# A change to a kernel

A Trainium2 kernel in Tile. Each change is traced through the code before it is run; then its result is given, and at the end why.

## The inputs

From the reference program:

~~~python
D_MODEL = 1024
BATCH = 1
SEQ = 512
DEPTH = 2
MIX_WIDTH = D_MODEL
POOL_WIDTH = MIX_WIDTH // 4
POOL_WINDOWS = (2, 4, 8, 16)
POOL_GROUPS = len(POOL_WINDOWS)
POOL_GROUP_DIM = POOL_WIDTH // POOL_GROUPS
HEAD_DIM = 64
ATTN_WIDTH = MIX_WIDTH - POOL_WIDTH
N_HEADS = ATTN_WIDTH // HEAD_DIM
DILATED_PATTERNS = ((128, 1), (512, 4), (2048, 16))
ROPE_THETA = 500000.0
ROPE_DIM = HEAD_DIM // 4
D_FF = 2816
IN_PROJ_WIDTH = POOL_WIDTH + 3 * ATTN_WIDTH
NORM_EPS = 1e-6
MASK_VALUE = -1e30
DEPTH_2 = 1
D_MIX = D_MODEL
D_A = D_MIX // 2
D_B = D_MIX - D_A
H_A = D_A // HEAD_DIM
H_B = D_B // HEAD_DIM
N_KV = 2
GQA = H_B // N_KV
D_KV = N_KV * HEAD_DIM
CHUNK = 128
CMP_BLOCK = 32
CMP_STRIDE = 16
CMP_HIDDEN = 256
SEL_BLOCK = 64
N_SELECT = 16
WINDOW = 512
Q_BLOCK = 128
N_GATES = 3
D_IN = 2 * D_A + D_B + 6 * D_KV + N_GATES * H_B
D_FF_2 = int(math.ceil(8 * D_MODEL / 3 / 256)) * 256
EPS = 1e-6
NEG = -1e30
FORCE = 1e4
_first_inputs = second_inputs
def setup_inputs(seed=0):
    out = dict(first_inputs(seed))
    for name, value in second_inputs(seed + 1).items():
        if name != "x":
            out[name + "_2"] = value
    return out
def setup_inputs(seed=0):
    import zlib
    import numpy as np
    out = dict(_drawn_inputs(seed))
    spreads = {}
    factors = {}
    for name, (base, spread) in spreads.items():
        noise = np.random.default_rng([zlib.crc32(name.encode()), seed]).standard_normal(out[name].shape)
        drawn = base * np.exp(spread * noise) if base else spread * noise
        out[name] = __import__('jax').numpy.asarray(drawn.astype(out[name].dtype))
    for name, factor in factors.items():
        out[name] = (out[name] * factor).astype(out[name].dtype)
    return out
~~~

## The kernel

This version passes the check below. Parts that the changes do not touch are left out, as marked.

~~~python
# ... lines 1 to 3 stand in the diff
F32 = mybir.dt.float32
F32R = mybir.dt.float32r
I32 = mybir.dt.int32
AF = mybir.ActivationFunctionType
ALU = mybir.AluOpType
AX = mybir.AxisListType
P = 128
S = 512
D = 1024
KC = D // P
# ... lines 14 to 19 stand in the diff
GAINS = (
    ("ffn1_norm", 0), ("ffn1_norm", 1), ("mix_norm", 0), ("mix_norm", 1),
    ("ffn2_norm", 0), ("ffn2_norm", 1), ("final_norm", None), ("norm_mix_w_2", 0),
    ("norm_ffn_w_2", 0), ("final_norm_w_2", None),
)
G_FFN1, G_MIX, G_FFN2, G_FIN, G_MIX2, G_FFN3, G_FIN2, G_AB, G_PROD = 0, 2, 4, 6, 7, 8, 9, 10, 11
# ... lines 26 to 37 left out
def constants():
    c = np.zeros((P, C_N), np.float32)
    p = np.arange(P)
    c[:, C_ID : C_ID + P] = np.eye(P)
    d = np.abs(p[:, None] - (np.arange(896)[None] - 384))
    m = (d <= 64).astype(int) + ((d % 4 == 0) & (d <= 256)) + (d % 16 == 0)
    c[:, C_BIAS : C_BIAS + 896] = np.where(m > 0, -np.log(np.maximum(m, 1)), -NEG)
    c[:, C_CAUS + 384 : C_CAUS + 512] = np.where(p[None] <= p[:, None], 0.0, -NEG)
    t = np.arange(S).reshape(TC, P).T[:, :, None]
    n = np.arange(32)
    c[:, C_CMP : C_CMP + 128] = np.where((16 * n + 31 <= t) & (n < 31), 0.0, -NEG).reshape(P, 128)
    c[:, C_ROWOK : C_ROWOK + 4] = (t[:, :, 0] >= 31)
    c[:, C_TRIL : C_TRIL + P] = p[:, None] <= p[None]
    for ch in range(2):
        for half in range(2):
            w = 2 << (2 * ch + half)
            rows = slice(64 * half, 64 * half + 64)
            pos = np.arange(S)
            cnt = np.minimum(pos + w - 1 - w // 2, S - 1) - np.maximum(pos - w // 2, 0) + 1
            ratio = w / cnt
            c[rows, C_EDGE + 16 * ch : C_EDGE + 16 * ch + 8] = ratio[:8]
            c[rows, C_EDGE + 16 * ch + 8 : C_EDGE + 16 * ch + 16] = ratio[-8:]
            c[rows, C_INVW + ch] = 1.0 / w
    c[:, C_FREQ : C_FREQ + 8] = np.float32(500000.0) ** (-np.arange(0, 16, 2, dtype=np.float32) / np.float32(16))
# ... lines 62 to 75 stand in the diff
            yield _u(w, k0, 4, c0, 256)
# ... lines 77 to 83 stand in the diff
        q, k, v = (w[:, 256 + 768 * j : 1024 + 768 * j] for j in range(3))
        yield from wide_units(q[:, :512])
        yield from wide_units(k[:, :512])
        yield _u(w, 0, 8, 0, P)
        yield _u(w, 0, 8, P, P)
        yield from wide_units(v[:, :512])
        for m in (q, k, v):
            yield _u(m, 0, 4, 512, 256)
            yield _u(m, 4, 4, 512, 256)
        yield from out_units(i["w_out"][l])
        yield from ffn_units(i["ffn2_w_gate"][l], i["ffn2_w_up"][l], i["ffn2_w_down"][l])
    w = i["w_in_2"][0]
    q = _by_kv(w[:, 1024:1536])
    for j in range(4):
        yield _u(q, 0, 8, j * P, P)
    for c0 in (1536, 1664, 1792, 2048):
        yield _u(w, 0, 8, c0, P)
    v = np.concatenate([w[:, 1920:2048], w[:, 2176:2328]], 1)
    for k0, nk in ((0, 3), (3, 3), (6, 2)):
        yield _u(v, k0, nk, 0, 280)
    for n in "kv":
        for k0 in range(0, 16, 4):
            yield _u(i[f"cmp_{n}_w1_2"][0], k0, 4, 0, 256)
    for c0 in (512, 768, 0, 256):
        yield _u(w, 0, 4, c0, 256)
        yield _u(w, 4, 4, c0, 256)
# ... lines 110 to 115 stand in the diff
    arrays = {}
    arrays["xT"] = i["x"][0].T.reshape(KC, P, S).transpose(1, 0, 2)
    arrays["pos"] = i["positions"][0].reshape(TC, P).T
    arrays["consts"] = constants()
    g = [np.asarray(i[n] if l is None else i[n][l]).reshape(KC, P).T for n, l in GAINS]
    a, b = i["out_norm_a_w_2"][0].reshape(4, P).T, _by_kv(i["out_norm_b_w_2"][0][None])[0].reshape(4, P).T
    arrays["gains"] = np.stack(g + [np.concatenate([a, b], 1)], 1)
    z = [i[f"cmp_pos_{n}_2"][0].reshape(16, 2, HD).transpose(1, 2, 0).reshape(P, 16) for n in "kv"]
    arrays["cmp_pos"] = np.stack(z, 1)
    z = [i[f"cmp_{n}_w2_2"][0].reshape(2, P, HD).transpose(1, 0, 2) for n in "kv"]
    arrays["cmp_w2"] = np.stack([np.concatenate([w, w], 2) for w in z], 1)
    arrays["ws"] = i["gmlp_ws_2"][0].transpose(2, 0, 1)
# ... lines 128 to 134 stand in the diff
    arrays["w"] = w
# ... lines 136 to 156 stand in the diff
        x = [keep.tile([P, S], F32, name=f"x{c}") for c in range(KC)]
        consts = keep.tile([P, C_KEEP], F32, name="consts")
        gains = keep.tile([P, NG * KC], F32, name="gains")
        ones = keep.tile([P, 1], F32, name="ones")
        G.memset(ones, 1.0)
        warm = keep.tile([P, 1], F32, name="warm")
        cos = keep.tile([P, TC, 8], F32, name="cos")
        sin = keep.tile([P, TC, 2, 8], F32, name="sin")
        ACT.activation(warm, ones, AF.Silu)
        nc.sync.dma_start(gains[:, : G_PROD * KC], A["gains"].rearrange("p a b -> p (a b)"))
# ... lines 167 to 203 stand in the diff
            PE.matmul(o, w[1], xx[0], start=False, stop=stop)
        def cut(hl, *ix):
            return hl[0][ix], hl[1][ix]
        pair = {}
        sums = {}
        def pair_tile(c):
            return (
                keep.tile([P, S], F32R, name=f"yh{c}", tag=f"yh{c}"),
                keep.tile([P, S], F32R, name=f"yl{c}", tag=f"yl{c}"),
            )
# ... lines 214 to 224 stand in the diff
            split_to(new_pair(c), src, g)
        def split_to(dst, src, g):
            h, l = dst
            ACT.activation(h, src, AF.Copy, scale=g)
            V.scalar_tensor_tensor(l, src, g, h.bitcast(F32), op0=ALU.mult, op1=ALU.subtract)
        def square(src, first, eng=G, on_vector=False):
            if first:
                sums["s"] = small.tile([P, S], F32, name="ss", tag="ss", bufs=1)
                ACT.activation(sums["s"], src, AF.Square)
            else:
                sq = small.tile([P, S], F32, name="sq", tag="sq", bufs=2)
                if on_vector:
                    V.tensor_mul(sq, src, src)
                else:
                    ACT.activation(sq, src, AF.Square)
                eng.tensor_add(sums["s"], sums["s"], sq)
        def rsqrt(r, v):
            n = r.shape[1]
            it = small.tile([P, 8], I32, name="rsi", tag="rsi")
            t = small.tile([P, 8], F32, name="rst", tag="rst")
            it, t = it[:, :n], t[:, :n]
            V.tensor_scalar(it, v.bitcast(I32), 1, None, op0=ALU.logical_shift_right)
            V.tensor_scalar(r.bitcast(I32), it, -1, 0x5F3759DF, op0=ALU.mult, op1=ALU.add)
            for _ in range(3):
                V.tensor_mul(t, r, r)
                V.scalar_tensor_tensor(t, t, -0.5, v, op0=ALU.mult, op1=ALU.mult)
                V.scalar_tensor_tensor(r, t, 1.5, r, op0=ALU.add, op1=ALU.mult)
        def row_factor(s, n, name):
            o = tbank("tst")
            for i in range(TC):
                PE.matmul(o[:, i : i + 1], s[:, i * P : (i + 1) * P], ones, start=True, stop=True)
            v = small.tile([P, TC], F32, name="rv", tag="rv")
            V.tensor_scalar(v, o[:, :TC], 1.0 / n, EPS, op0=ALU.mult, op1=ALU.add)
            r = small.tile([P, TC], F32, name=name, tag="rfac", bufs=6)
            rsqrt(r, v)
            return r
        def spread_out(r):
            o = tbank("tbc")
            for i in range(TC):
                PE.transpose(o[:, i * P : (i + 1) * P], r[:, i : i + 1].to_broadcast([P, P]), ident)
            return o
        def spread(r, b=None):
            o = spread_out(r)
            if b is None:
                b = small.tile([P, S], F32, name="rbc", tag="rbc", bufs=1)
            ACT.copy(b, o)
            return b
        def two_first(n_mid, mid=None, late=None):
            u = [unit(), unit()]
            o = [bank(), bank()]
            def mm(j, k):
                mm3(o[j], cut(u[j], slice(None), slice(k * P, (k + 1) * P)), pair[k], k == 0, k == KC - 1)
            for k in range(KC - 1):
                mm(0, k)
            got = mid() if mid else None
            for k in range(KC - 1):
                mm(1, k)
            got2 = late(got) if late else got
            mm(0, KC - 1)
            mm(1, KC - 1)
            return o, got2
        def one():
            u = unit()
            o = bank()
# ... lines 289 to 328 stand in the diff
            for k0 in range(0, KC, kper):
                u = unit()
                for k in range(k0, min(k0 + kper, KC)):
                    c0 = (k - k0) * ncol
                    for t in range(TC):
                        tok = slice(t * P, (t + 1) * P)
                        mm3(o[t][:, :ncol], cut(pair[k], slice(None), tok),
                            cut(u, slice(None), slice(c0, c0 + ncol)), k == 0, k == KC - 1)
                if k0 == 0 and after_first:
                    got = after_first()
                if between:
                    between()
            return (o, got) if after_first else o
        rope = {}
        def rope_tables():
            with tc.tile_pool(name="rope", bufs=1) as pool:
                pi = pool.tile([P, TC], I32, name="pi")
                nc.sync.dma_start(pi, A["pos"])
                pf = pool.tile([P, TC], F32, name="pf")
                V.tensor_copy(pf, pi)
                ang = pool.tile([P, TC, 8], F32, name="ang")
                V.tensor_tensor(ang, pf.unsqueeze(2).to_broadcast([P, TC, 8]),
                                consts[:, C_FREQ : C_FREQ + 8].unsqueeze(1).to_broadcast([P, TC, 8]), op=ALU.mult)
                n = pool.tile([P, TC, 8], F32, name="n")
                two_pi = 2 * np.pi
                rest, cw = two_pi, []
                for bits in (9, 10, 11):
                    e = 2.0 ** (bits - 1 - np.floor(np.log2(rest)))
                    cw.append(np.floor(rest * e) / e)
                    rest -= cw[-1]
                cw.append(float(np.float32(rest)))
                def reduce(a, unit_, shift):
                    V.tensor_scalar(n, a, float(1 / (two_pi * unit_)), shift, op0=ALU.mult, op1=ALU.add)
                    V.tensor_scalar(n, n, 12582912.0, None, op0=ALU.add)
                    V.tensor_scalar(n, n, -12582912.0, None, op0=ALU.add)
                    for c in cw:
                        V.scalar_tensor_tensor(a, n, float(-c * unit_), a, op0=ALU.mult, op1=ALU.add)
                reduce(ang, 1024.0, 0.0)
                angc = pool.tile([P, TC, 8], F32, name="angc")
                V.tensor_copy(angc, ang)
                reduce(ang, 1.0, 0.0)
                reduce(angc, 1.0, 0.25)
                V.tensor_scalar(angc, angc, float(np.pi / 2), None, op0=ALU.add)
                top = float(np.nextafter(np.float32(np.pi), np.float32(0)))
                for t in (ang, angc):
                    V.tensor_scalar(t, t, top, -top, op0=ALU.min, op1=ALU.max)
                ACT.activation(cos, angc, AF.Sin)
                ACT.activation(sin[:, :, 1, :], ang, AF.Sin)
                V.tensor_scalar(sin[:, :, 0, :], sin[:, :, 1, :], -1.0, None, op0=ALU.mult)
                rope["cos"], rope["sin"] = cos, sin
# ... lines 379 to 385 left out
        def fill_k(k, src, copy=V.tensor_copy):
# ... lines 387 to 417 left out
        def narrow(xn, evac):
            us = [unit(), unit()]
# ... lines 420 to 433 left out
        def mix(l, nxt):
            with tc.tile_pool(name="mix", bufs=2) as pool:
# ... lines 436 to 442 left out
                def stage(w, o, t, r):
# ... lines 444 to 447 left out
                    b = pool.tile([P, 8, 2, 8], F32, name="rb", tag="rb", bufs=1)[:, :n]
                    cs = rope["cos"][:, t, :].unsqueeze(1).to_broadcast([P, n, 8])
                    sn = rope["sin"][:, t]
                    x1, x2 = v[:, :, 0:8], v[:, :, 8:16]
# ... lines 452 to 470 left out
                    pw = small.tile([P, S], F32, name="sq", tag="sq", bufs=2)[:, : 2 * P].rearrange("p (a b) -> p a b", a=2)
# ... lines 472 to 483 left out
                def pool_sums(vp, ch):
                    acc, got = vp, []
                    lo, hi = 0, 544
                    for w in (1, 2, 4, 8)[: 4 if ch else 2]:
                        b = work("win")
                        before, after = (1, 0) if w == 1 else (w // 2, w // 2)
# ... lines 490 to 521 left out
                    def f():
                        for _ in range(next(n)):
                            turn(st, [(nm, next(left))])
# ... lines 525 to 527 left out
                rb = spread(r)
# ... lines 529 to 536 left out
                def beside():
                    def staged(rr, st):
                        def evac(t, o):
                            w = pool.tile([P, 256], F32, name="st4", tag="st4", bufs=4)
                            st.append(stage(w, o, t, rr))
                        return evac
# ... lines 543 to 545 left out
                    for nm, rr in (("q", rq), ("k", r), ("v", None)):
                        st = []
                        for n, piece in enumerate(narrow(xn, staged(rr, st) if rr is not None else evac_v)):
                            if n == TURN and last:
                                turn(*last)
                            yield
                        last = st, [(nm, 4), (nm, 5)]
                    for ch in range(2):
                        h, lo = new_pair(ch)
                        ACT.activation(h, yp[ch], AF.Copy)
                        V.tensor_sub(lo, yp[ch], h.bitcast(F32))
                    pair[2], pair[3] = early[0], early[1]
                    yield from out_part(0, first)
                def first(d, o):
                    V.tensor_add(x[d], o, x[d])
                def second(d, o):
# ... lines 562 to 568 stand in the diff
                prob, pt, outp, den = {}, {}, {}, {}
                def qk_step(t):
                    h, i = divmod(t, TC)
                    pr, half = divmod(h, 2)
                    o = bank()
                    scores(o, qk["q", pr], qk["k", pr], half, slice(i * P, (i + 1) * P), slice(None))
                    return o
                def exp_step(t, o):
# ... lines 577 to 579 left out
                    V.tensor_tensor_reduce(p[:, :S], o, bias[:, b0 : b0 + S], 1.0, 3e38, ALU.add, ALU.min, st[:, 0:1])
                    ACT.activation(p[:, :S], p[:, :S], AF.Exp, bias=st[:, 0:1], scale=-1.0, accum_out=st[:, 2:3])
                    prob[t] = (p, st)
                def norm_step(t):
                    p, st = prob[t]
                    V.reciprocal(st[:, 3:4], st[:, 2:3])
                    G.tensor_scalar(p[:, :S], p[:, :S], st[:, 3:4], 1.0, op0=ALU.mult, op1=ALU.mult)
                def turn_step(t):
                    h, j = divmod(t, TC)
                    o = tbank()
                    for i in range(TC):
                        PE.transpose(o[:, i * P : (i + 1) * P], prob[h * TC + i][0][:, j * P : (j + 1) * P], ident)
                    hh = pool.tile([P, S], F32R, name="pth", tag="pth", bufs=2)
                    ACT.activation(hh, o, AF.Copy)
# ... lines 594 to 598 left out
                def pv_step(t):
                    h, j = divmod(t, TC)
                    pr, half = divmod(h, 2)
# ... lines 602 to 607 left out
                    if j == TC - 1:
# ... lines 609 to 611 left out
                        join(y, o, half, small.tile([P, S], F32, name="sq", tag="sq", bufs=2))
                        if half:
                            if pr < 2:
                                early[pr] = [pool.tile([P, S], F32R, name="qk", tag="qk", bufs=28) for _ in range(2)]
                            else:
                                new_pair(2 + pr)
                            hh, ll = early[pr] if pr < 2 else pair[2 + pr]
                            ACT.activation(hh, y, AF.Copy)
                            (V if pr == 5 else G).tensor_sub(ll, y, hh.bitcast(F32))
                NS = NH * TC
                side, early, xn = beside(), {}, dict(pair)
                for t in range(NS + LP):
# ... lines 624 to 632 left out
                        exp_step(t, sc)
                    if 0 <= t - LT < NS:
                        low_step(t - LT, *turned)
                    for _ in range(2 if t < 20 else 1 + (t % 3 == 0)):
# ... lines 637 to 644 stand in the diff
                    return cm.tile([P, S], F32, name=name, tag="work", bufs=8)
                def hilo(name, shape, p=pool):
                    return p.tile(shape, F32R, name=name + "h", bufs=1), p.tile(shape, F32R, name=name + "l", bufs=1)
                def parts_of(name, n, shape):
                    return [pool.tile(shape, F32R, name=f"{name}{j}", bufs=1) for j in range(n)]
# ... lines 650 to 654 left out
                gate = pool.tile([P, P], F32, name="gate", bufs=1)[:, : TC * 24].rearrange("p (a b) -> p a b", a=TC)
# ... lines 656 to 658 left out
                nc.sync.dma_start(gateb, A["gate_b"])
                nc.sync.dma_start(caus, A["consts"][:, C_CAUS : C_CAUS + S])
                nc.sync.dma_start(cmpb, A["consts"][:, C_CMP : C_CMP + P].rearrange("p (a b) -> p a b", a=TC))
                def scaled(o, r, scale=1.0):
                    w = work("fm")
                    V.scalar_tensor_tensor(w, o, scale, r, op0=ALU.mult, op1=ALU.mult)
                    return w
                c0 = float(np.sqrt(2 / np.pi))
                c1 = float(np.sqrt(8 * 0.044715 * c0))
                def gelu(dst, o, r, rc, q):
                    h = pool.tile([P, 256], F32, name="gh", tag="gh", bufs=2)[: o.shape[0]]
                    ACT.activation(h, o, AF.Copy, scale=r)
                    ACT.activation(q, o, AF.Square, scale=rc)
# ... lines 672 to 677 left out
                    r = small.tile([P, TC], F32, name="rf", tag="rfac", bufs=6)
# ... lines 679 to 683 left out
                def both(_):
                    r1 = row_factor(sums["s"], D, "rf")
                    tot = work("s2")
                    for c in range(KC):
                        sq = work("q2") if c else tot
# ... lines 689 to 692 left out
                with tc.tile_pool(name="cm", bufs=1) as cm:
# ... lines 694 to 706 left out
                    rb = spread(rho)
# ... lines 708 to 715 left out
                    for j in range(2):
                        ws = work("ws")
# ... lines 718 to 766 left out
                    def hidden_t(h):
# ... lines 768 to 771 left out
                        src = o[:, 0:128].rearrange("p (c n) -> p c n", c=2)[:, :, 0:62]
# ... lines 773 to 784 left out
                with tc.tile_pool(name="at", bufs=2) as at:
# ... lines 786 to 789 left out
                    def place(t):
                        hk, i = divmod(t, TC)
                        h, kind = divmod(hk, 2)
                        pr, half = divmod(h, 2)
                        return pr, half, KINDS[kind], TC - 1 - i if h else i
                    def qk_step(t):
                        pr, half, kind, i = place(t)
# ... lines 797 to 808 left out
                    def norm_step(t):
                        pr, half, kind, i = place(t)
# ... lines 811 to 830 left out
                    def pv_step(t):
                        pr, half, kind, j = place(t)
# ... lines 833 to 853 left out
                            join(y, o, half, small.tile([P, S], F32, name="sq", tag="sq", bufs=2))
# ... lines 855 to 878 left out
                    def cmp_turn(pr, half):
                        p, _ = cmp_p.pop((pr, half))
# ... lines 881 to 888 left out
                    def compressed():
# ... lines 890 to 895 left out
                        for g, rows in enumerate((TOP, BOT)):
                            src = o[:, 31 * g : 31 * g + 31]
# ... lines 898 to 914 left out
                    def beside():
                        def half_of(name, done=None):
                            h = at.tile([P, TC, 256], F32, name=name, tag="uv", bufs=3)
                            def evac(t, o):
                                q = at.tile([P, 256], F32, name="gq", tag="gq")
                                gelu(h[:, t, :], o[:, :256], rhalf[:, t : t + 1], rcube[:, t : t + 1], q)
                                if done:
                                    done(t, h)
                            yield h
                            yield from narrow(xn, evac)
                        def square_sum(acc):
                            def f(t, h):
                                sq = small.tile([P, S], F32, name="sq", tag="sq")
                                ACT.activation(sq[:, :256], h[:, t, :], AF.Square, accum_out=acc[:, t : t + 1])
# ... lines 929 to 958 left out
                        def gated(j):
                            for h0 in (4 * j, 4 * j + 2):
                                o = bank("sv")
                                for h in (h0, h0 + 1):
                                    oo = o[:, (h - h0) * 256 : (h - h0 + 1) * 256]
                                    mm3(oo, cut(wss, slice(None), h), tuple(w[:, h].rearrange("p c d -> p (c d)") for w in vs), True, True)
                                    oo = oo.rearrange("p (c d) -> p c d", d=HD)
# ... lines 966 to 986 left out
                    def step(t):
# ... lines 988 to 999 left out
                        if t < NS:
                            pr, half = divmod(t // 8, 2)
# ... lines 1002 to 1004 left out
                            if t % 8 == (5 if early_ else 1):
                                cmp_scores(pr, half)
                            if t % 8 == (6 if early_ else 3):
                                cmp_norm(pr, half)
                            if t == 8:
                                cmp_turn(0, 0)
                            if t % 8 == 5 and not early_:
                                cmp_turn(pr, half)
# ... lines 1013 to 1018 left out
                        add_scaled(d, o, fac["a"])
                    def second(d, o):
                        if d == 0:
                            fac["b"] = spread(row_factor(sums["s"], 512, "rf"))
# ... lines 1023 to 1029 stand in the diff
                        step(t)
                        for _ in range(1 + (t % 3 > 0)):
                            next(side, None)
                    state["spare"] = 0
# ... lines 1034 to 1072 stand in the diff
    import concourse.bacc as bacc
    import concourse.tile as tile
    from concourse.bass_utils import run_bass_kernel_spmd
    i = {n: np.asarray(a) for n, a in inputs.items()}
# ... lines 1077 to 1083 stand in the diff
    r = run_bass_kernel_spmd(nc, [{f"in_{n}": a for n, a in arrays.items()}], core_ids=[0])
    y = r.results[0]["out_0"]
    return np.ascontiguousarray(y.transpose(2, 1, 0).reshape(1, S, D))
~~~

## The check

Each version is built for the chip and then run in the instruction-level simulator with its race detector on. The run must end, and the outputs must be finite and agree with the reference within bounds. A version can fail by a data race, a semaphore race, a deadlock, NaN or inf, wrong values, a read of memory that it has not written, or a refusal by the build. The simulator fills memory that was never written with NaN and refuses most reads of bytes that still belong to an earlier tile. Tile gives a tile its slot at its first write; tiles of one tag take their slots in the order in which the code first writes them, while other ready work may be reordered; a deadlock over slots is found when the kernel is built.

## Change 1, to the kernel above

~~~diff
--- before.py
+++ after.py
@@ -1,3 +1,4 @@
+from contextlib import contextmanager
 import numpy as np
 import concourse.bass as bass
 from concourse import mybir
@@ -14,6 +15,7 @@
 FF = 2816
 NF = FF // P
 TC = S // P
+HALF = S // 2
 HD = 64
 EPS = 1e-6
 NEG = -1e30
@@ -62,14 +64,31 @@
     return c
 def _u(w, k0, nk, c0, nc):
     return w[k0 * P : (k0 + nk) * P, c0 : c0 + nc].reshape(nk, P, nc).transpose(1, 0, 2).reshape(P, nk * nc)
-DOWN = ((0, 8), (8, 8), (16, 6))
+PRODUCTS = ("W11", "S1", "S2", "W12", "S3", "S4", "W22")
+BLOCKS = {"W11": ((0, 0),), "S1": ((1, 0), (1, 1)), "W12": ((0, 1),)}
+PHASES = ((0, 1), (2, 3, 4), (5, 6, 7), (8, 9, 10))
+D_ORDER = (0, 4, 1, 5, 2, 6, 3, 7)
+def ffn_plan():
+    for ph, pairs in enumerate(PHASES):
+        todo = [(ph, p, n) for p in pairs for n in PRODUCTS]
+        ds = [(ph - 1, d) for d in D_ORDER] if ph else []
+        for i, t in enumerate(todo):
+            yield t
+            for j, d in enumerate(ds):
+                if (j + 1) * len(todo) // len(ds) == i + 1:
+                    yield d
+    for d in D_ORDER:
+        yield len(PHASES) - 1, d
 def ffn_units(wg, wu, wd):
-    for f in range(NF):
-        yield _u(wg, 0, 8, f * P, P)
-        yield _u(wu, 0, 8, f * P, P)
-    for d in range(KC):
-        for k0, nk in DOWN:
-            yield _u(wd, k0, nk, d * P, P)
+    for t in ffn_plan():
+        if len(t) == 2:
+            pairs = PHASES[t[0]]
+            yield "D", [_u(wd, 2 * pairs[0], 2 * len(pairs), t[1] * P, P)]
+        else:
+            yield t[2], [
+                np.concatenate([_u(w, 4 * j, 4, (2 * t[1] + i) * P, P) for w in (wg, wu)], 1)
+                for i, j in BLOCKS.get(t[2], ())
+            ]
 def out_units(w):
     for k0 in (0, 4):
         for c0 in range(0, D, 256):
@@ -77,7 +96,7 @@
 def wide_units(w):
     for k in range(0, 8, 2):
         yield _u(w, k, 2, 0, 512)
-def units(i):
+def stages(i):
     for l in range(2):
         yield from ffn_units(i["ffn1_w_gate"][l], i["ffn1_w_up"][l], i["ffn1_w_down"][l])
         w = i["w_in"][l]
@@ -110,6 +129,9 @@
     wo = i["w_o_2"][0]
     yield from out_units(np.concatenate([wo[:512], _by_kv(wo[512:].T).T]))
     yield from ffn_units(i["w_gate_2"][0], i["w_up_2"][0], i["w_down_2"][0])
+def units(i):
+    for u in stages(i):
+        yield u if isinstance(u, tuple) else ("u", [u])
 def _by_kv(w):
     return w.reshape(-1, 2, 4, HD).transpose(0, 2, 1, 3).reshape(-1, 512)
 def kernel_arrays(i):
@@ -128,7 +150,7 @@
     arrays["bs"] = i["gmlp_bs_2"][0].T
     arrays["gnorm"] = np.broadcast_to(i["gmlp_norm_w_2"][0], (P, 512))
     arrays["gate_b"] = np.broadcast_to(i["gate_b_2"][0], (P, 24))
-    us = list(units(i))
+    us = [a for _, group in units(i) for a in group]
     w = np.zeros((len(us), P, 1024), np.float32)
     for j, u in enumerate(us):
         w[j, :, : u.shape[1]] = u
@@ -136,21 +158,22 @@
     arrays["pool_w"] = i["pool_w"].reshape(2, 2, P, HD).transpose(2, 0, 1, 3)
     arrays["pool_s"] = i["pool_scale"].reshape(2, 2, P).transpose(2, 0, 1)
     return {n: np.ascontiguousarray(a) for n, a in arrays.items()}
-def tile_blocks(tc, A, out, phases=("all",)):
+def tile_blocks(tc, A, out):
     nc = tc.nc
     V, ACT, G, PE = nc.vector, nc.scalar, nc.gpsimd, nc.tensor
-    def on(ph):
-        return "all" in phases or ph in phases
     with (
         tc.tile_pool(name="keep", bufs=1) as keep,
         tc.tile_pool(name="wraw", bufs=3) as wraw,
         tc.tile_pool(name="wspl", bufs=3) as wspl,
         tc.tile_pool(name="small", bufs=2) as small,
-        tc.tile_pool(name="ps", bufs=6, space=bass.MemoryType.PSUM) as ps,
+        tc.tile_pool(name="ps", bufs=2, space=bass.MemoryType.PSUM) as ps,
         tc.tile_pool(name="pst", bufs=2, space=bass.MemoryType.PSUM) as pst,
     ):
+        def xbank(j, name):
+            return ps.tile([P, S], F32, name=name, tag=f"x{j}")
         def bank(name="mm"):
-            return ps.tile([P, S], F32, name=name, tag="mm")
+            state["bank"] = (state["bank"] + 1) % 3
+            return xbank(state["bank"], name)
         def tbank(name="tp"):
             return pst.tile([P, S], F32, name=name, tag="tp")
         keep.tile([P, 96], F32, name="pad")
@@ -167,37 +190,127 @@
         ident = consts[:, C_ID : C_ID + P]
         def gain(i, c):
             return gains[:, i * KC + c : i * KC + c + 1]
-        NU = A["w"].shape[0]
-        LOAD, SPLIT = 3, 2
-        raws, parts = {}, {}
-        state = {"next": 0, "dma": 0, "split": 0, "spare": 0}
-        width = A["widths"]
-        def load_unit(j):
-            n = width[j]
-            t = wraw.tile([P, 1024], F32, name="wr", tag="wr")
-            nc.sync.dma_start(t[:, :n], A["w"][j, :, :n])
-            raws[j] = t
-        def split_unit(j):
-            n = width[j]
-            r = raws.pop(j)
+        PLAN, SPLIT = A["plan"], 2
+        first_load = [0]
+        for _, ws in PLAN:
+            first_load.append(first_load[-1] + len(ws))
+        widths = [w for _, ws in PLAN for w in ws]
+        owner = [(j, k) for j, (_, ws) in enumerate(PLAN) for k in range(len(ws))]
+        HOMES = {"wr": 3, "wq": 3, "wd": 3}
+        raws, parts, made, open_ = {}, {}, {}, {h: [] for h in HOMES}
+        state = {"next": 0, "dma": 0, "add": 0, "split": 0, "spare": 0, "bank": 0, "pair": 0, "ffn": None}
+        def home(m):
+            j, _ = owner[m]
+            name = PLAN[j][0]
+            if name == "u":
+                return "wr"
+            if name in ("D", "W12"):
+                return "wd"
+            return "wq" if homes_of[j] % 2 else "wr"
+        homes_of, n = {}, 0
+        for j, (name, _) in enumerate(PLAN):
+            if name == "u":
+                n = 0
+            elif name == "W11":
+                n += 1
+            homes_of[j] = n - 1
+        def load_unit():
+            m = state["dma"]
+            h = home(m)
+            if len(open_[h]) >= HOMES[h] or (h != "wr" and state["ffn"] is None):
+                return False
+            n = widths[m]
+            pool = wraw if h == "wr" else state["ffn"]
+            t = pool.tile([P, 1024], F32, name=h, tag=h, bufs=HOMES[h])
+            nc.sync.dma_start(t[:, :n], A["w"][m, :, :n])
+            raws[m] = t
+            open_[h].append(m)
+            state["dma"] += 1
+            return True
+        def done(m):
+            raws.pop(m)
+            open_[home(m)].remove(m)
+        def loads(j):
+            while state["dma"] < first_load[min(j + 1, len(PLAN))]:
+                if not load_unit():
+                    return False
+            return True
+        def source(j):
+            name, ws = PLAN[j]
+            m = first_load[j]
+            if name in ("u", "D"):
+                return raws[m], ws[0], [m]
+            g = group(j)
+            if name == "W11":
+                g["11"] = m
+                return raws[m], 1024, []
+            if name == "S1":
+                g["21"], g["22"] = m, m + 1
+                t = g["s1"] = state["ffn"].tile([P, 1024], F32, name="wt", tag="wt", bufs=2)
+                V.tensor_add(t, raws[m], raws[m + 1])
+                return t, 1024, []
+            if name == "S2":
+                t = g["s2"] = state["ffn"].tile([P, 1024], F32, name="wt", tag="wt", bufs=2)
+                V.tensor_add(t, g["s1"], raws[g["11"]])
+                return t, 1024, []
+            if name == "W12":
+                g["12"] = m
+                return raws[m], 1024, []
+            if name == "S3":
+                t = raws[g["21"]]
+                V.tensor_add(t, t, raws[g["11"]])
+                return t, 1024, [g["11"], g["21"]]
+            if name == "S4":
+                t = raws[g["12"]]
+                V.tensor_add(t, t, g["s2"])
+                return t, 1024, [g["12"]]
+            return raws[g["22"]], 1024, [g["22"]]
+        groups = {}
+        def group(j):
+            while PLAN[j][0] != "W11":
+                j -= 1
+            return groups.setdefault(j, {})
+        def high(j):
+            if PLAN[j][0] not in ("u", "W11") and state["ffn"] is None:
+                return False
+            if not loads(j):
+                return False
+            src, n, free = source(j)
             h = wspl.tile([P, 1024], F32R, name="wh", tag="wh")
+            ACT.activation(h[:, :n], src[:, :n], AF.Copy)
+            made[j] = src, n, free, h
+            return True
+        def low(j):
+            src, n, free, h = made.pop(j)
             l = wspl.tile([P, 1024], F32R, name="wl", tag="wl")
-            ACT.activation(h[:, :n], r[:, :n], AF.Copy)
             eng = G if state["spare"] and j % state["spare"] == 0 else V
-            state["low"] = eng.tensor_sub(l[:, :n], r[:, :n], h[:, :n].bitcast(F32)).ins
+            state["low"] = eng.tensor_sub(l[:, :n], src[:, :n], h[:, :n].bitcast(F32)).ins
+            for m in free:
+                done(m)
             parts[j] = (h, l)
+        def highs(n):
+            while state["add"] < min(n, len(PLAN)) and high(state["add"]):
+                state["add"] += 1
+        def lows(n):
+            while state["split"] < min(n, state["add"]):
+                low(state["split"])
+                state["split"] += 1
+            loads(state["split"] + 1)
         def ahead(n):
-            while state["split"] < min(n, NU):
-                while state["dma"] < min(state["split"] + LOAD, NU):
-                    load_unit(state["dma"])
-                    state["dma"] += 1
-                split_unit(state["split"])
-                state["split"] += 1
-        def unit():
+            while state["split"] < min(n, len(PLAN)):
+                loads(state["split"] + 2)
+                s = state["split"]
+                highs(s + 1)
+                lows(s + 1)
+                if state["split"] == s:
+                    break
+        def take():
             j = state["next"]
             state["next"] += 1
-            ahead(j + 1 + SPLIT)
             return parts.pop(j)
+        def unit():
+            ahead(state["next"] + 1 + SPLIT)
+            return take()
         def mm3(o, w, xx, start, stop):
             PE.matmul(o, w[0], xx[0], start=start, stop=False)
             PE.matmul(o, w[0], xx[1], start=False, stop=False)
@@ -214,11 +327,30 @@
         def new_pair(c):
             pair[c] = pair_tile(c)
             return pair[c]
-        def prep(c, g):
-            split(c, g)
-            square_x(c)
         def square_x(c):
             square(x[c], c == 0, V if c >= KC - 2 else G)
+        def prep_a(c, g):
+            t = small.tile([P, S], F32, name="sq", tag="sq", bufs=2)
+            ACT.activation(t, x[c], AF.Copy, scale=gain(g, c))
+            V.tensor_sub(t[:, HALF:], t[:, :HALF], t[:, HALF:])
+            h, l = new_pair(c)
+            ACT.activation(h, t, AF.Copy)
+            V.tensor_sub(l, t, h.bitcast(F32))
+        def prep_b(c, g):
+            b = state["ffn"].tile([P, 4, HALF], F32, name="b4", tag="cc", bufs=2)
+            r = state["ffn"].tile([P, 4, HALF], F32, name="r3", tag="cc", bufs=2)[:, :3]
+            ACT.activation(b[:, 0:2], x[c + 4], AF.Copy, scale=gain(g, c + 4))
+            ACT.activation(b[:, 2:4], x[c], AF.Copy, scale=gain(g, c))
+            V.tensor_sub(r[:, 1], b[:, 1], b[:, 3])
+            V.scalar_tensor_tensor(r[:, 0], r[:, 1], -1.0, b[:, 2], op0=ALU.mult, op1=ALU.subtract)
+            V.scalar_tensor_tensor(r[:, 2], r[:, 0], -1.0, b[:, 0], op0=ALU.mult, op1=ALU.subtract)
+            h, l = rest[c] = [state["ffn"].tile([P, 3, HALF], F32R, name=f"r{e}{c}", tag=f"r{e}{c}", bufs=1) for e in "hl"]
+            ACT.activation(h, r, AF.Copy)
+            yh, yl = new_pair(c + 4)
+            ACT.activation(yh, b[:, 0:2], AF.Copy)
+            V.tensor_sub(l, r, h.bitcast(F32))
+            V.tensor_sub(yl, b[:, 0:2], yh.bitcast(F32))
+        rest = {}
         def split(c, g):
             split_of(c, x[c], gain(g, c))
         def split_of(c, src, g):
@@ -289,40 +421,120 @@
             for k in range(KC):
                 mm3(o, cut(u, slice(None), slice(k * P, (k + 1) * P)), pair[k], k == 0, k == KC - 1)
             return o
+        def operand(name, c):
+            if name in ("W11", "S1"):
+                t, j = pair[c], name == "S1"
+            elif name in ("W12", "S4"):
+                t, j = pair[c + 4], name == "S4"
+            else:
+                t, j = [p.rearrange("p a b -> p (a b)") for p in rest[c]], ("S2", "S3", "W22").index(name)
+            return cut(t, slice(None), slice(j * HALF, (j + 1) * HALF))
         def ffn(coef, nxt):
-            with tc.tile_pool(name="ffn", bufs=2) as pool:
-                a = []
-                def gate(g, u, rb):
-                    t1 = pool.tile([P, S], F32, name="t1", tag="t1")
-                    V.tensor_mul(t1, g, rb)
-                    ACT.activation(t1, t1, AF.Silu)
-                    t2 = pool.tile([P, S], F32, name="t2", tag="t2")
-                    V.tensor_mul(t2, u, rb)
-                    V.tensor_mul(t2, t2, t1)
-                    h = pool.tile([P, S], F32R, name="ah", tag="ah", bufs=NF)
-                    l = pool.tile([P, S], F32R, name="al", tag="al", bufs=NF)
-                    ACT.activation(h, t2, AF.Copy)
-                    V.tensor_sub(l, t2, h.bitcast(F32))
-                    a.append((h, l))
-                o, rb = two_first(
-                    0,
-                    mid=lambda: row_factor(sums["s"], D, "rf"),
-                    late=lambda r: spread(r),
-                )
-                gate(*o, rb)
-                for f in range(1, NF):
-                    g = one()
-                    u = one()
-                    gate(g, u, rb)
-                for d in range(KC):
-                    o = bank()
-                    for k0, nk in DOWN:
-                        u = unit()
-                        for k in range(nk):
-                            mm3(o, cut(u, slice(None), slice(k * P, (k + 1) * P)), a[k0 + k],
-                                k0 + k == 0, k0 + k == NF - 1)
+            pool = state["ffn"]
+            a, got, cc, snap = {}, {}, {}, {}
+            later = []
+            def snapshot(name, o, scale=1.0):
+                t = snap[name] = pool.tile([P, S], F32, name="snap", tag="snap", bufs=3)
+                ACT.activation(t, o, AF.Copy, scale=scale)
+            def chunk(f):
+                if f not in cc:
+                    cc[f] = pool.tile([P, 2, 2, HALF], F32, name="cc", tag="cc", bufs=2)
+                return cc[f]
+            def flat(t, half):
+                return t[:, half].rearrange("p a b -> p (a b)")
+            def finish(f):
+                t = cc.pop(f)
+                g, u = t[:, :, 0], t[:, :, 1]
+                rb = got["rb"].rearrange("p (a b) -> p a b", a=2)
+                def one():
+                    V.tensor_tensor(t, t, rb.unsqueeze(2).to_broadcast([P, 2, 2, HALF]), op=ALU.mult)
+                    ACT.activation(g, g, AF.Silu)
+                def two():
+                    V.tensor_mul(g, g, u)
+                    h, l = a[f] = [pool.tile([P, 2, HALF], F32R, name=f"a{e}", tag=f"a{e}", bufs=12) for e in "hl"]
+                    ACT.activation(h, g, AF.Copy)
+                def three():
+                    h, l = a[f]
+                    V.tensor_sub(l, g, h.bitcast(F32))
+                    a[f] = [w.rearrange("p a b -> p (a b)") for w in (h, l)]
+                later.append([three, two, one])
+            def evac_act(t, o):
+                if len(t) == 3:
+                    n = t[2]
+                    if n in ("W11", "S1", "S2"):
+                        snapshot(n, o[n])
+                    elif n == "W22":
+                        ACT.activation(flat(chunk(2 * t[1] + 1), 0), o[n], AF.Copy, scale=-1.0)
+            def evac(t, o):
+                if len(t) == 2:
+                    d = t[1]
                     V.scalar_tensor_tensor(x[d], o, coef, x[d], op0=ALU.mult, op1=ALU.add)
-                    nxt(d)
+                    if t[0] == len(PHASES) - 1:
+                        nxt(d)
+                    return
+                _, p, n = t
+                if n == "W12":
+                    V.tensor_add(flat(chunk(2 * p), 0), o[n], snap["W11"])
+                elif n == "S3":
+                    V.scalar_tensor_tensor(flat(chunk(2 * p + 1), 1), o[n], -1.0, snap["S1"], op0=ALU.mult, op1=ALU.subtract)
+                elif n == "S4":
+                    V.tensor_add(flat(chunk(2 * p), 1), o[n], snap["S2"])
+                    finish(2 * p)
+                elif n == "W22":
+                    finish(2 * p + 1)
+            def rest_of():
+                for steps in list(later):
+                    steps.pop()()
+                    if not steps:
+                        later.remove(steps)
+            def product(o, w, n, start):
+                for j in range(2):
+                    for c in range(4):
+                        m = 512 * j + c * P
+                        wh, wl = cut(w, slice(None), slice(m, m + P))
+                        xh, xl = operand(n, c)
+                        oo = o[:, j * HALF : (j + 1) * HALF]
+                        PE.matmul(oo, wh, xh, start=start and j == 0 and c == 0, stop=False, skip_group_check=True)
+                        PE.matmul(oo, wh, xl, start=False, stop=False, skip_group_check=True)
+                        PE.matmul(oo, wl, xh, start=False, stop=c == 3, skip_group_check=True)
+            before = None
+            highs(state["next"] + 3)
+            lows(state["next"] + 3)
+            o = {}
+            for i, t in enumerate(ffn_plan()):
+                w = take()
+                if len(t) == 2:
+                    ks = [f for p in PHASES[t[0]] for f in (2 * p, 2 * p + 1)]
+                    while t[0] == len(PHASES) - 1 and later:
+                        rest_of()
+                    od = tbank("dn")
+                    for k, f in enumerate(ks):
+                        mm3(od, cut(w, slice(None), slice(k * P, (k + 1) * P)), a[f], k == 0, k == len(ks) - 1)
+                    now = t, od
+                else:
+                    n = t[2]
+                    if n == "W11":
+                        o = {}
+                        o["W11"] = o["S2"] = o["S3"] = o["W22"] = xbank(0, "x1")
+                    elif n == "S1":
+                        o["S1"] = o["S4"] = xbank(1, "x3")
+                    elif n == "W12":
+                        o["W12"] = xbank(2, "x2")
+                    product(o[n], w, n, n in ("W11", "S1", "W12"))
+                    now = t, dict(o)
+                if before:
+                    evac_act(*before)
+                highs(state["next"] + SPLIT)
+                if before:
+                    evac(*before)
+                rest_of()
+                lows(state["next"] + SPLIT)
+                before = now
+                if i == 2:
+                    r = row_factor(sums["s"], D, "rf")
+                if i == 3:
+                    got["rb"] = spread(r)
+            evac(*before)
         def wide(ncol, kper, after_first=None, between=None):
             o = [bank() for _ in range(TC)]
             got = None
@@ -562,7 +774,7 @@
                     first(d, o)
                     square_x(d)
                     if d < 4:
-                        split(d, nxt)
+                        prep_a(d, nxt)
                 NH = 12
                 TURN = 2
                 LT, LP = 5, 7
@@ -637,8 +849,6 @@
                         next(side, None)
                 run(side)
                 run(out_part(4, second))
-                for c in range(4, KC):
-                    split(c, nxt)
         def mix2(nxt):
             with tc.tile_pool(name="mix2", bufs=2) as pool:
                 def work(name):
@@ -1023,7 +1233,7 @@
                         add_scaled(d, o, fac["b"])
                         square_x(d)
                         if d < 4:
-                            split(d, nxt)
+                            prep_a(d, nxt)
                     side, early, xn = beside(), {}, dict(pair)
                     state["spare"] = 1
                     for t in range(NS + LP):
@@ -1034,39 +1244,62 @@
                     run(side)
                     pair[4] = early[0]
                     run(out_part(4, second))
-                    for c in range(4, KC):
-                        split(c, nxt)
         V.tensor_mul(gains[:, G_PROD * KC : (G_PROD + 1) * KC], gains[:, G_FIN * KC : (G_FIN + 1) * KC],
                      gains[:, G_MIX2 * KC : (G_MIX2 + 1) * KC])
+        @contextmanager
+        def layers(g=None):
+            with tc.tile_pool(name="ffn", bufs=2) as pool:
+                state["ffn"] = pool
+                if g is not None:
+                    for c in range(4):
+                        prep_b(c, g)
+                yield
+                state["ffn"] = None
+        def next_ffn(g):
+            def f(d):
+                if d < 4:
+                    prep_a(d, g)
+                else:
+                    prep_b(d - 4, g)
+                square_d(d)
+            return f
+        def square_d(d):
+            square(x[d], d == 0, V if d % 4 == 3 else G)
+        def next_mix(g):
+            def f(d):
+                split(d, g)
+                square_d(d)
+            return f
         for c in range(KC):
             if c in (1, 4):
-                load_unit(state["dma"])
-                state["dma"] += 1
+                load_unit()
             nc.sync.dma_start(x[c], A["xT"][:, c, :])
         nc.sync.dma_start(consts, A["consts"][:, :C_KEEP])
+        with layers():
+            for c in range(4):
+                prep_a(c, G_FFN1)
+                if c == 0:
+                    ahead(1)
+            ahead(2)
+            for c in range(4):
+                prep_b(c, G_FFN1)
+            for c in range(KC):
+                square(x[c], c == 0, V if c >= KC - 2 else G, c % 2 == 1)
+            rope_tables()
+            ffn(0.5, next_mix(G_MIX))
+        mix(0, G_FFN2)
+        with layers(G_FFN2):
+            ffn(0.5, next_ffn(G_FFN1 + 1))
+            ffn(0.5, next_mix(G_MIX + 1))
+        mix(1, G_FFN2 + 1)
+        with layers(G_FFN2 + 1):
+            ffn(0.5, next_mix(G_PROD))
+        mix2(G_FFN3)
+        with layers(G_FFN3):
+            ffn(1.0, square_d)
+        rb = spread_out(row_factor(sums["s"], D, "rf"))
         for c in range(KC):
-            split(c, G_FFN1)
-            if c == 0:
-                ahead(1)
-        ahead(2)
-        for c in range(KC):
-            square(x[c], c == 0, V if c >= KC - 2 else G, c % 2 == 1)
-        rope_tables()
-        for l in range(2):
-            if on(f"ffn1_{l}"):
-                ffn(0.5, lambda d: prep(d, G_MIX + l))
-            if on(f"mix_{l}"):
-                mix(l, G_FFN2 + l)
-            if on(f"ffn2_{l}"):
-                ffn(0.5, lambda d: prep(d, G_PROD if l else G_FFN1 + 1))
-        if on("mix2"):
-            mix2(G_FFN3)
-        if on("ffn3"):
-            ffn(1.0, lambda d: square_x(d))
-        if on("fin"):
-            rb = spread_out(row_factor(sums["s"], D, "rf"))
-            for c in range(KC):
-                V.scalar_tensor_tensor(x[c], x[c], gain(G_FIN2, c), rb, op0=ALU.mult, op1=ALU.mult)
+            V.scalar_tensor_tensor(x[c], x[c], gain(G_FIN2, c), rb, op0=ALU.mult, op1=ALU.mult)
         for c in range(KC):
             nc.sync.dma_start(out[:, c, :], x[c])
 def kernel(**inputs):
@@ -1077,7 +1310,7 @@
     arrays = kernel_arrays(i)
     nc = bacc.Bacc("TRN2", target_bir_lowering=False, num_devices=1, dynamic_dma_scratch_size=1024)
     A = {n: nc.dram_tensor(f"in_{n}", a.shape, mybir.dt.from_np(a.dtype), kind="ExternalInput").ap() for n, a in arrays.items()}
-    A["widths"] = [u.shape[1] for u in units(i)]
+    A["plan"] = [(n, [u.shape[1] for u in us]) for n, us in units(i)]
     out = nc.dram_tensor("out_0", (P, KC, S), F32, kind="ExternalOutput").ap()
     with tile.TileContext(nc) as tc:
         tile_blocks(tc, A, out)
~~~

### Trace

1. Hunks in order.
 - Imports and `HALF` = 256.
 - `PRODUCTS`, `BLOCKS`, `PHASES`, `ffn_plan`, `ffn_units`: the FFN weights become seven block products per pair of output chunks, with down-projection tasks interleaved by phase.
 - `stages`/`units`, `us`: units become named groups; `A["plan"]` replaces `A["widths"]`.
 - PSUM: pool `ps` goes from one tag × 6 to tags x0, x1, x2 × 2; `pst` stays at 2.
 - Loader: raws live in tags wr, wq, wd (3 each), sums in `wt` (2), splits in wh/wl (3).
 - `prep_a`, `prep_b`: operand sums in `pair[c]`, `rest[c]`, `pair[c+4]`.
 - `ffn`: banks x0 to x2, tags snap (3), cc (2), ah/al (12 each), steps queued in `later`.
 - mix, mix2 and the main sequence: `prep_a` and `layers` replace split.

2. Is the algebra right? Let X11, X12 be the first four k-chunks by token half, and X21, X22 the other four. `prep_a` leaves X11 and X11−X12. `prep_b` gives r1 = X22−X12, r0 = X12−X22−X11, r2 = X11+X22−X12−X21. Bank x0 holds W11·X11, then adds (W11+W21+W22)·r0. After S3 it holds −W21·X11 + W22(X12−X22−X11). The line `-1.0, snap["S1"] ... ALU.subtract` gives W21·X12+W22·X22. W22·r2 and scale −1.0 give W21·X11+W22·X21. `W12` plus snap W11 is the first block, and S4 plus snap S2 reduces to W11·X12+W12·X22. All four blocks come out right.

3. Do the flags hold? `start and j == 0 and c == 0` clears the bank's bits once. The j=1 half then overwrites its own columns, because its bits are clear, and later products add. The Trainium skill's PSUM page states exactly this: first_mm clears the whole bank over the written quadrants, and a later matmul overwrites where the bit is clear. S2, S3, W22 and S4 reuse a bank without start. Does a snapshot precede the next addition? The W11 snapshot is written after S1's product, and S1 uses x1. S2's snapshot follows W12's product in x2, and S3's read follows S4's in x1. Each read is ahead of the next write to its bank.

4. Bank count: three tags × 2 plus `pst` 2 makes 8 banks of 2 KiB, the full PSUM. `wide` takes four through `bank()`: x1, x2, x0, x1. The second x1 has its own slot.

5. Can the loader starve? An even pair puts W11, W21, W22 in wr (3 open); an odd pair uses wq; W12 and D use wd. W11 and W21 are freed at S3's low, W22 at its own, W12 at S4's. The next pair uses the other home. At the start `load_unit` runs twice with `state["ffn"]` None, and `homes_of[0]` is 0, so both land in wr. `ahead(1)` and `ahead(2)` run inside `layers`. wh: after `take` at task i, highs reach i+2, so i, i+1 and i+2 hold the three slots, and the one recycled is i−1's, whose product has been traced. `wt` alternates s1 and s2; s2's last use, at S4, precedes the next pair's S2.

6. Are the shapes in `prep_b` legal? `ACT.activation(yh, b[:, 0:2], AF.Copy)` pairs [128, 512] with [128, 2, 256], equal element counts, both contiguous. No printed line settles whether the builder compares shapes; some risk of a refusal stays.

7. cc and snap slots. `chunk(2p)` is first written at W12's evacuation, `chunk(2p+1)` at S3's; the next pair's W12 comes at least four tasks after this pair's last finish begins. snap's three slots rotate W11, S1, S2, with every last read before the reuse. No cycle appears.

8. Who writes `a[f]` before a down task reads it? `finish` appends `[three, two, one]`, and `rest_of` pops one step per list per task. `one` scales and applies Silu, `two` multiplies g by u, creates the tiles and writes h, and `three` writes l by `V.tensor_sub(l, g, h.bitcast(F32))` and replaces `a[f]` by the flattened views. So a chunk needs three `rest_of` calls. Evacuation lags its product by one task, and a D's matmuls stand ahead of that task's `rest_of`.

9. Run the first boundary. Phase 0 is `(0, 1)`: 14 products, no D, as `ds` is empty for ph = 0. Phase 1 has 21 products and 8 D. The first D comes where 1·21//8 = 2 equals i+1, that is, after S1. Tasks: 12 is S4 of pair 1, 13 W22 of pair 1, 14 W11 of pair 2, 15 S1, 16 D(0, 0).
 - Task 13: evacuates S4, `finish(2)`; `rest_of`: one(2).
 - Task 14: evacuates W22, `finish(3)`; `rest_of`: two(2), one(3).
 - Task 15: `rest_of`: three(2), two(3).
 - Task 16: `ks` = [0, 1, 2, 3]; `mm3(od, ..., a[f], ...)` runs for f = 3, while three(3) is still queued for this task's own `rest_of`.

10. Does something drain the queue first? The only drain is `while t[0] == len(PHASES) - 1 and later`, and here t[0] is 0 against 3. So at task 16 `a[3]` is still the list made in `two`: h written, l created but never written. The second matmul of `mm3`, `PE.matmul(o, w[0], xx[1], ...)`, reads that l. Since a tile's slot comes with its first write, the matmul names bytes that no earlier instruction wrote for this tile. Dependency tracking cannot put it after the later `tensor_sub`; the code order makes the matmul the earlier one.

11. Do other boundaries share it? Phase 1 ends with a D at 8·21//8 = 21, after the last W22. Then finish(9) and one fall in that D, two in W11, three in S1, and the next phase's D follows: complete. Phase 2 to 3 is the same inside the products. The final Ds are covered by the drain loop, and the trailing D of phase 2 evacuates W22 of pair 10 first. Only the first boundary is short, by one step, and it recurs in each of the five `ffn` calls.

12. The same early read also hands h as [128, 2, 256] against an output of 512 columns. That could be a refusal instead, but contiguous data of equal count is also what `prep_b` passes, so it is the weaker reading.

13. Weighing: the algebra, flags, banks, loader and slots close. The read of chunk 3's low part at task 16 of the first FFN is fixed by trace order, on every schedule, and nothing reaches an output before it. The forecast is a read of a tile that has not been written. A shape refusal is the chief alternative, and wrong values or NaN the lesser ones.

Verdict before the run: it reads memory that it has not written, or goes out of bounds (chance of passing: 6 in 100).

### Result

The version read memory that it had not written, or went out of bounds.

~~~text
RuntimeError: Attempt to read data for sbuf tensor al_838 (id: 146) accessed memory that's uninitialized
~~~

## Trying a fix

Step 10 found it: al_838 is the low-half tag "al" of chunk 3, read by task 16's `mm3` before `three` writes it. The message's id 146 identifies the tensor only. The repair must finish queued steps before every D, because the existing drain covers only the last phase.

~~~diff
--- before.py
+++ after.py
@@ -506,5 +506,5 @@
                 if len(t) == 2:
                     ks = [f for p in PHASES[t[0]] for f in (2 * p, 2 * p + 1)]
-                    while t[0] == len(PHASES) - 1 and later:
+                    while later:
                         rest_of()
                     od = tbank("dn")
~~~

At task 16 the drain now runs `three(3)` before `mm3`, so the low half is written and `a[3]` holds flattened views. Other D tasks only run queued steps earlier, in unchanged order per chunk; `got["rb"]` already exists. The twelve ah/al slots still cover one phase beside the next. A race or value error in the later layers could have been hidden, but the algebra and bank order recount correctly. Chance of passing: 83 in 100.

The patched version passed the check.

The pass confirms that `while later:` puts every queued write ahead of a D's reads; the patched version was not run on a chip. That is a cure. "The repair must finish queued steps before every D" overstates it: step 11 finds only the first boundary short, and the last phase already drained. The patch gives up some staggering of steps around other Ds. Placing phase 1's first D one task later in `ffn_plan` is another place to mend, by the count of step 9; it was not run.

## Why change 1 failed

The rule, that a matmul's read needs an earlier write, comes from the check and the message. Before the change, `gate` wrote both parts of a chunk before `a.append((h, l))`, and the down loop began only after all `NF` chunks. The sum would be wrong on a chip too (not run): by the code, nothing orders the later `tensor_sub` before the matmul, which adds whatever bytes lie there into the sum.

The trace in hindsight. Steps 8 to 10 decide the case and hold. Step 11 holds as well: at the later boundaries `three` ends in the S1 task before the next phase's D, and the last phase drains.

The patched version's pass shows that the build accepts the `prep_b` copy doubted in step 6. The early unflattened `a[3]` of step 12 no longer reaches a matmul, so that pass does not test it. Step 4's order x1, x2, x0, x1 rests on left-out callers of `bank()`; any four calls in a row repeat just one tag, which has two slots.

To carry over. Where a producer is split into deferred steps drained one per task, count the steps still queued at the first consumer of every phase, and check that every write to the tiles the consumer looks up stands earlier in the code order than its read.
